# A change to a kernel

A Trainium2 kernel in raw Bass. Each change is traced through the code before it is run; then its result is given, and at the end why.

## The inputs

From the reference program:

~~~python
D_MODEL = 1024
BATCH = 1
SEQ = 256
DEPTH = 2
HEAD_DIM = 64
N_HEADS = D_MODEL // HEAD_DIM
SB_HEADS = N_HEADS // 4
DIL_HEADS = N_HEADS - SB_HEADS
DIL_PATTERNS = ((128, 1), (512, 4), (2048, 16))
DIL_GROUP_HEADS = DIL_HEADS // len(DIL_PATTERNS)
OUT_WIDTH = (SB_HEADS + DIL_GROUP_HEADS) * HEAD_DIM
BLOCK = 128
N_BUCKETS = 32
MAX_DISTANCE = 2048
D_FF = 2816
RWKV_HEAD = 64
RWKV_HEADS = D_MODEL // RWKV_HEAD
D_DECAY_LORA = 64
D_AAA_LORA = 64
D_GATE_LORA = 160
NORM_EPS = 1e-6
GN_EPS = 64e-5
NEG_INF = -1e30
N_EVEN = (DEPTH + 1) // 2
N_ODD = DEPTH // 2
D_PLE = 256
D_POOL = 512
D_CONV = D_MODEL - D_POOL
POOL_WINDOWS = (2, 4, 8, 16)
N_POOL_GROUPS = len(POOL_WINDOWS)
POOL_GROUP_DIM = D_POOL // N_POOL_GROUPS
CONV_WIDTH = 31
D_IN_PROJ = D_POOL + 2 * D_CONV
D_FF_DENSE = 2816
N_EXPERTS = 8
TOP_K = 2
D_FF_EXPERT = 3584
N_DENSE = (DEPTH + 1) // 2
N_MOE = DEPTH // 2
DEEPNORM_ALPHA = (2.0 * DEPTH) ** 0.25
DEEPNORM_BETA = (8.0 * DEPTH) ** -0.25
def setup_inputs(seed=0):
    out = dict(first_inputs(seed))
    for name, value in second_inputs(seed + 1).items():
        if name != "x":
            out[name + "_2"] = value
    return out
def setup_inputs(seed=0):
    import zlib
    import numpy as np
    out = dict(_drawn_inputs(seed))
    spreads = {}
    factors = {'attn_q_norm': 7.901,
     'attn_k_norm': 7.716,
     'rw_w1': 8.0,
     'rw_w2': 8.0,
     'rw_a2': 2.903,
     'rw_kk': 80.579,
     'rw_lnx_b': 8.0,
     'pool_scale_2': 23.347,
     'conv_b_2': 6.582,
     'conv_ln_g_2': 27.573,
     'conv_ln_b_2': 29.994}
    for name, (base, spread) in spreads.items():
        noise = np.random.default_rng([zlib.crc32(name.encode()), seed]).standard_normal(out[name].shape)
        drawn = base * np.exp(spread * noise) if base else spread * noise
        out[name] = __import__('jax').numpy.asarray(drawn.astype(out[name].dtype))
    for name, factor in factors.items():
        out[name] = (out[name] * factor).astype(out[name].dtype)
    return out
~~~

## The kernel

This version passes the check below. Parts that the changes do not touch are left out, as marked.

~~~python
from contextlib import ExitStack
import numpy as np
import concourse.bass as bass
from concourse import mybir
F32 = mybir.dt.float32
F32R = mybir.dt.float32r
ALU = mybir.AluOpType
ACT = mybir.ActivationFunctionType
AX_X = mybir.AxisListType.X
P = 128
D = 1024
T = 256
KT = D // P
# ... lines 14 to 72 left out
        at = CONST_AT[name]
# ... lines 74 to 86 left out
    before = (row < col).astype(np.float32)
# ... lines 88 to 163 left out
    def step(self, name):
        self.count += 1
        if self.counted:
            assert self.value[name] == self.count, (name, self.value[name], self.count)
        else:
            assert name not in self.value, name
            self.value[name] = self.count
        return self.semaphore, 1
    def at(self, name):
        return self.semaphore, self.value[name] if self.counted else 1
    def recount(self):
        self.count, self.counted = 0, True
class Uncounted:
    def silent(self, *args, **kwargs):
        return self
    matmul = transpose = activation = copy = mul = tensor_tensor = tensor_scalar = tensor_tensor_scan = silent
# ... lines 180 to 185 left out
        self.hidden = track(f"{name}_hidden_done")
        self.down = track(f"{name}_down_done")
class Kernel:
    def __init__(self, nc, ctx, dram, out):
# ... lines 190 to 205 left out
        source, scratch = sb_rounded("source", 2 * KT * T)
        self.source = source[:, 0:KT * T], source[:, KT * T:2 * KT * T]
        self.source_scratch = scratch[:, 0:KT * T], scratch[:, KT * T:2 * KT * T]
        self.source_pairs = source
        hidden_hi, self.hidden_scratch = sb_rounded("hidden_hi", 4 * T)
        self.hidden = hidden_hi, sb("hidden_lo", 4 * T, F32R)
        self.x = sb("x_T", KT * T)
        at = nc.sbuf_base
        self.xn = sb("normed_T", KT * T)
        other_hi = nc.alloc_sbuf_tensor_at("other_source_hi", [P, KT * T], F32R, offset=at)
        at = nc.sbuf_base
# ... lines 217 to 229 left out
        self.bank = [ctx.enter_context(nc.psum_tensor(f"bank{i}", [P, 512], F32)) for i in range(8)]
# ... lines 231 to 244 left out
        self.src_hi, self.src = track("source_hi_ready"), track("source_ready")
# ... lines 246 to 249 left out
        self.at_mm, self.at_act = track("attn_products_done"), track("attn_scalar_done")
# ... lines 251 to 272 left out
        self.unit = {(name, i): n for n, (name, i, _) in enumerate(stream)}
# ... lines 274 to 284 left out
        self.slot, self.landing, self.before = [], [], []
# ... lines 286 to 309 left out
        at = CONST_AT[name]
# ... lines 311 to 313 left out
    def raw_unit(self, name, i, rows=P, cols=UNIT):
        return self.raw_slots[self.slot[self.unit[name, i]]][0:rows, 0:cols]
    def weights(self, j):
        at = slice((j % HALVES) * HALF, (j % HALVES + 1) * HALF)
# ... lines 318 to 320 left out
def blk(tile, k, w=T):
    return tile[:, k * w:(k + 1) * w]
# ... lines 323 to 325 left out
def ahead(k, name, i, part, done, most=HALVES):
    n = k.unit[name, i]
    if part is None:
        before = [j for j, (m, _) in enumerate(k.halves) if m < n]
# ... lines 330 to 335 left out
def split_hi(k, name, i, part=None, most=HALVES):
    for j in ahead(k, name, i, part, k.hi_done, most):
# ... lines 338 to 343 left out
        k.act.copy(k.weights(j)[0], raw_half(k, j)).then_inc(k.w_hi_ready, 1)
        k.hi_done = j + 1
def split_lo(k, name, i, part=None, most=HALVES):
    for j in ahead(k, name, i, part, k.lo_done, most):
        hi, lo = k.weights(j)
        k.dve.wait_ge(k.w_hi_ready, j + 1)
        k.dve.tensor_tensor(lo, raw_half(k, j), hi.bitcast(F32), ALU.subtract).then_inc(k.w_ready, 1)
# ... lines 351 to 356 left out
def mm3(k, dst, w, at, src, src_at, start, stop, shared, moving_weights=False):
    for i, (a, b) in enumerate(((0, 0), (0, 1), (1, 0))):
        lhsT, rhs = (src[b][:, src_at], w[a][:, at]) if moving_weights else (w[a][:, at], src[b][:, src_at])
        ins = mm(k, dst, lhsT, rhs, start and i == 0, stop and i == 2, shared)
    return ins
def source_hi(k, fill, i, piece, width=T, src_hi=None):
    src_hi = src_hi or k.src_hi
    k.act.copy(blk(k.source[0], i, width), piece).then_inc(*src_hi.step((fill, i)))
def source_lo(k, fill, i, piece, width=T, src_hi=None, src=None):
    src_hi, src = src_hi or k.src_hi, src or k.src
    k.dve.wait_ge(*src_hi.at((fill, i)))
    k.dve.tensor_tensor(blk(k.source[1], i, width), piece, blk(k.source[0], i, width).bitcast(F32),
                        ALU.subtract).then_inc(*src.step((fill, i)))
# ... lines 370 to 399 left out
def centre_vector(k, f, z, n_k):
    k.dve.wait_ge(*k.norm_roots.at((f, "mean")))
    for i in range(n_k):
        k.dve.tensor_tensor(blk(z, i), blk(z, i), k.mean[:, :], ALU.subtract).then_inc(*k.normed.step((f, "centred", i)))
# ... lines 404 to 421 left out
    at = ROWS_AT[f]
    return k.arena[:, at:at + D], k.arena[:, at + D:at + 2 * D]
def norm_rows_load(k, f):
    at, (name, layer) = ROWS_AT[f], f
# ... lines 426 to 437 left out
def token_norm_vector(k, f, z, centred, ready, by_halves=False):
# ... lines 439 to 446 left out
    def scale(q):
        tt, c = divmod(q, 2)
        k.dve.wait_ge(*k.normed.at((f, "moments", tt)))
        k.dve.scalar_tensor_tensor(quarter(centred, q), z(q), n.mean[tt], quarter(gain, c), ALU.subtract, ALU.mult)\
# ... lines 451 to 509 left out
def turned_low_vector(k, fill, f, banks, bias, high, low, kt):
    k.dve.wait_ge(*k.src_hi.at((fill, kt | 1)))
    k.dve.scalar_tensor_tensor(low(kt), turned(k, banks, kt), k.col(bias, f[1] * KT + kt), high(kt).bitcast(F32),
                               ALU.add, ALU.subtract).then_inc(*k.src.step((fill, kt)))
# ... lines 514 to 524 left out
def split_x_scalar(k, fill, x_ready, f, src_hi=None):
    for i in range(KT):
        k.act.wait_ge(*x_ready.at((f, i)))
        source_hi(k, fill, i, blk(k.x, i), src_hi=src_hi)
def split_x_vector(k, fill, src_hi=None, src=None, residual=None):
    for i in range(KT):
        if residual is not None and i % (KT // 2) == 0:
            residual(range(i, i + KT // 2))
        source_lo(k, fill, i, blk(k.x, i), src_hi=src_hi, src=src)
def both_parts(k, bank, w, j, tiles, ready):
    for kt, at in tiles:
# ... lines 536 to 538 left out
    for kt, at in tiles:
# ... lines 540 to 543 left out
def ffn_tensor(k, f, tr, names, first, n, late=False):
    gate_name, up_name, down_name = names
    for i in range(n):
        banks = unit_banks(k, i)
        for part, name in ((0, gate_name), (1, up_name)):
            for s in range(2):
                j = k.half[name, first + i, s]
                k.pe.wait_ge(k.w_hi_ready, j + 1)
                for b in range(2):
# ... lines 553 to 556 left out
                    tiles = [(s * KT // 2 + k4, slice(k4 * CHUNK + b * P, k4 * CHUNK + (b + 1) * P)) for k4 in range(KT // 2)]
                    awaited = i == 0 and part == 0 and b == 0
                    ins = both_parts(k, banks[b][part], k.weights(j), j, tiles,
                                     lambda kt: k.pe.wait_ge(*k.src.at((f, kt))) if awaited else None)
# ... lines 561 to 578 left out
def down_tokens_tensor(k, f, tr, name, first, i, n, with_x=False):
    for b in range(2):
# ... lines 581 to 588 left out
        for q in range(4):
            tt, c = divmod(q, 2)
            at = (2 * (i % 2) + b) * T + tt * P
            ins = mm3(k, k.bank[q][:, :], k.weights(j), slice(c * WIDE, (c + 1) * WIDE), k.hidden, slice(at, at + P),
                      i == 0 and b == 0 and not with_x, False, True, True)
        ins.then_inc(k.w_read, 1)
def last_down_tokens_tensor(k, f, tr, name, u, i):
# ... lines 596 to 598 left out
    for q in range(4):
        tt, c = divmod(q, 2)
        for b in range(2):
            at = (2 * (i % 2) + b) * T + tt * P
            ins = mm3(k, k.bank[q][:, :], k.weights(halves[b]), slice(c * WIDE, (c + 1) * WIDE), k.hidden, slice(at, at + P),
                      False, b == 1, True, True)
        ins.then_inc(*tr.down.step((f, q)))
def down_tensor(k, f, tr, name, first, i, n):
    for b in range(2):
# ... lines 608 to 612 left out
        for c in range(KT):
            at = (2 * (i % 2) + b) * T
            ins = mm3(k, k.bank[c // 2][:, (c % 2) * T:(c % 2 + 1) * T], k.weights(j), slice(c * P, (c + 1) * P),
                      k.hidden, slice(at, at + T), i == 0 and b == 0 and c % 2 == 0, i == n - 1 and b == 1, True)
# ... lines 617 to 619 left out
def ffn_scalar(k, f, tr, names, first, n, late=False):
# ... lines 621 to 626 left out
    def low(i, b, tile, part):
        bank = unit_banks(k, i)[b][part]
        k.act.copy(blk(tile, 2 * (i % 2) + b), bank[:, T:2 * T]).then_inc(*tr.gates.step((f, i, b, ("gate", "up")[part])))
    for i in range(n):
# ... lines 631 to 645 left out
        for b in range(2):
# ... lines 647 to 650 left out
            k.act.copy(blk(k.hidden[0], j), blk(k.act_buf, j)).then_inc(*tr.gates.step((f, i, b, "hi")))
# ... lines 652 to 658 left out
def ffn_vector(k, f, tr, names, first, n, late=False):
# ... lines 660 to 669 left out
    for i in range(n):
# ... lines 671 to 693 left out
        for b in range(2):
            j = 2 * (i % 2) + b
            k.dve.wait_ge(*tr.gates.at((f, i, b, "hi")))
            k.dve.tensor_tensor(blk(k.hidden[1], j), blk(k.act_buf, j), blk(k.hidden[0], j).bitcast(F32), ALU.subtract)\
# ... lines 698 to 723 left out
def half_ffn_scalar(k, which, before):
    f = f"half{which}"
    for i in range(KT):
# ... lines 727 to 735 left out
        k.act.activation(ffn_source(k, 0, i), blk(k.x, i), ACT.Copy,
                         scale=k.col("ffn_norm", which * KT + i)).then_inc(*k.src_hi.step((f, i)))
# ... lines 738 to 745 left out
def half_ffn_vector(k, which, residual=None):
    f = f"half{which}"
    for i in range(KT):
        if residual is not None and i in (0, KT // 2):
# ... lines 750 to 754 left out
        k.dve.wait_ge(*k.src_hi.at((f, i)))
        k.dve.scalar_tensor_tensor(ffn_source(k, 1, i), blk(k.x, i), k.col("ffn_norm", which * KT + i),
                                   ffn_source(k, 0, i).bitcast(F32), ALU.mult, ALU.subtract)\
            .then_inc(*k.src.step((f, i)))
# ... lines 759 to 769 left out
def project_tensor(k, name, i, bank, fill=None, tokens_first=False, between=None, blocks=1):
    for s in range(2):
        jh = k.half[name, i, s]
        k.pe.wait_ge(k.w_ready, jh + 1)
        for j in range(2):
            for k4 in range(KT // 2):
                kt = s * KT // 2 + k4
                if fill is not None and j == 0:
                    k.pe.wait_ge(*k.src.at((fill, kt // blocks)))
                at, src_at = slice(k4 * CHUNK + j * P, k4 * CHUNK + (j + 1) * P), slice(kt * T, (kt + 1) * T)
                if tokens_first:
                    at = slice(k4 * CHUNK, (k4 + 1) * CHUNK)
                    src_at = slice(kt * T + j * P, kt * T + (j + 1) * P)
                ins = mm3(k, k.bank[bank][:, j * T:(j + 1) * T], k.weights(jh), at, k.source, src_at,
# ... lines 784 to 787 left out
class AttentionTiles:
    def __init__(self, k):
        A = KT * T
        self.Q, self.K, self.V = k.arena[:, 0:A], k.arena[:, A:2 * A], k.arena[:, 2 * A:3 * A]
        at = 3 * A
# ... lines 793 to 798 left out
        self.merged = k.arena[:, at:at + 4 * T]
# ... lines 800 to 805 left out
    def unit(self, i):
        tile, block = (self.Q, 2 * (i - 2)) if i < 6 else (self.K, 2 * (i - 5))
        return tile[:, block * T:(block + 2) * T]
    def norm_tiles(self, i):
        return [self.work[:, (2 * (i - 3) + j) % 4 * 2 * T:((2 * (i - 3) + j) % 4 + 1) * 2 * T] for j in range(2)]
    def task(self, j, tt):
        return self.slot[2 * (j % 2) + 1 - tt]
NORM_AFTER = {5: (3, 4), 6: (5,), 7: (6,), 8: (7,), 9: (8,)}
BY_TOKENS = (2, 9, 10, 11)
# ... lines 815 to 821 stand in the diff
    return i - 4 if i < 6 else i - 2
def task_banks(k, j, tt):
    return [k.bank[b] for b in TASK_BANKS[j % 2, tt]]
def attention_tensor(k):
    a = AttentionTiles(k)
    for i in range(12):
        if i >= 4:
            n = unit_before(i)
            k.pe.wait_ge(*(k.at_dve if n < 2 else k.at_act).at(("unit", n)))
# ... lines 831 to 847 left out
            for h in range(SB_HEADS):
                stick_values_tensor(k, a, h)
        if i == 10:
            dilated_logits_tensor(k, a, 0)
    dilated_turn_tensor(k, a, 0)
    attention_out_tensor(k, 0, 0, range(0, 4))
    dilated_values_tensor(k, a, 0)
# ... lines 855 to 862 stand in the diff
    for tt in range(TT):
        k.pe.wait_ge(*k.at_act.at(("values", 2, tt)))
    for s in range(2):
        attention_out_tensor(k, 0, s, range(4, KT))
    dilated_values_tensor(k, a, 3)
    for s in range(2):
        attention_out_tensor(k, 1, s, range(KT))
# ... lines 870 to 880 stand in the diff
        ins.then_inc(k.w_read, 1)
def token_sums_tensor(k):
    bank = k.bank[SUMS_BANK]
    k.pe.wait_ge(*k.square_sum.at(("attn", 1)))
    mm(k, bank[:, 0:T], k.con("ones"), blk(k.sq, 0), True, True)
    for tt in range(TT):
        ins = mm(k, bank[:, T + tt:T + tt + 1], k.sq[:, tt * P:(tt + 1) * P], k.con("ones")[:, 0:1], True, True)
    ins.then_inc(*k.norm_sums.step(("attn", "square")))
def stick_scores_tensor(k, a, h):
    rows, block, bank = slice(HEAD * (h % 2), HEAD * (h % 2) + HEAD), h // 2, k.bank[h]
    k.pe.wait_ge(*k.at_dve.at(("unit", 1)))
# ... lines 892 to 897 left out
    bank, plus, between = k.bank[h], a.slot[h][:, N_LOGIT:2 * N_LOGIT], a.slot[h][:, 2 * N_LOGIT:3 * N_LOGIT]
# ... lines 899 to 904 left out
def stick_values_tensor(k, a, h):
    rows, bank, wt = slice(HEAD * (h % 2), HEAD * (h % 2) + HEAD), k.bank[h], a.slot[h][:, 3 * N_LOGIT:4 * N_LOGIT]
    k.pe.wait_ge(*k.at_act.at(("unit", 2)))
    k.pe.wait_ge(*k.at_dve.at(("weights", h)))
    mm(k, bank[rows, 0:T], a.V[:, h * HEAD:(h + 1) * HEAD], wt[:, 0:T], True, False, True)
    mm(k, bank[rows, P:T], a.V[:, D + h * HEAD:D + (h + 1) * HEAD], wt[:, T:N_LOGIT], False, True, True)\
        .then_inc(*k.at_mm.step(("stick_values", h)))
def dilated_logits_tensor(k, a, j):
    rows = slice(HEAD * (j % 2), HEAD * (j % 2) + HEAD)
    if j == 0:
        k.pe.wait_ge(*k.at_dve.at(("normed", 8)))
        k.pe.wait_ge(*k.at_act.at(("stick_values", SB_HEADS - 1)))
    for tt in (1, 0):
        n_keys = P * (tt + 1)
        per_bank = min(N_GROUPS, 512 // n_keys)
        if j >= 2:
            k.pe.wait_ge(*k.at_act.at(("values", j - 2, tt)))
# ... lines 922 to 937 left out
def dilated_values_tensor(k, a, j):
    rows = slice(HEAD * (j % 2), HEAD * (j % 2) + HEAD)
    for tt in (1, 0):
        n, pt = N_GROUPS * (tt + 1), a.task(j, tt)[:, N_GROUPS * T:2 * N_GROUPS * T]
        k.pe.wait_ge(*k.at_act.at(("turned", j, tt, (n - 1) // 4)))
        for p in range(n):
            g, s_tile = p // (tt + 1), p % (tt + 1)
            head = SB_HEADS + GROUP_HEADS * g + j
            ins = mm(k, task_banks(k, j, tt)[0][rows, 0:P],
# ... lines 947 to 952 stand in the diff
def attention_scalar(k):
    a = AttentionTiles(k)
    for i in range(KT):
        k.act.wait_ge(*k.x_added.at(("half0", i)))
        k.act.activation(blk(k.source[0], i), blk(k.x, i), ACT.Copy, scale=k.col("mix_norm", i))\
            .then_inc(*k.src_hi.step(("attn", i)))
    squares_scalar(k, "attn", k.x, KT, lambda i: None)
    k.act.mul(a.minus, k.con("ident"), -1.0).then_inc(*k.at_act.step("minus"))
    for i in range(12):
        split_hi(k, "attn_w_in", i, 0)
        if i == 3:
            for h in range(SB_HEADS):
                soft = a.slot[h][:, 0:N_LOGIT]
                k.act.wait_ge(*k.at_act.at(("exp", h)))
                k.act.activation(soft, soft, ACT.Ln, bias=k.con("one"), scale=1.0).then_inc(*k.at_act.step(("ln", h)))
# ... lines 968 to 974 left out
        bank = k.bank[unit_bank(i)]
        if i in BY_TOKENS:
# ... lines 977 to 983 left out
            ins.then_inc(*k.at_act.step(("unit", i)))
        elif i >= 2:
            k.act.wait_ge(*k.taken("attn_w_in", i))
            k.act.copy(a.unit(i), bank[:, :])
            if i >= 7:
                k.act.wait_ge(*k.at_mm.at(("head_sum", i - 4)))
            k.act.activation(head_square(k, i), bank[:, :], ACT.Square).then_inc(*k.at_act.step(("unit", i)))
        if i == 2:
            for h in range(SB_HEADS):
                soft = a.slot[h][:, 0:N_LOGIT]
                k.act.wait_ge(*k.at_mm.at(("stick", h)))
                k.act.activation(soft, k.bank[h][:, 0:N_LOGIT], ACT.Abs).then_inc(*k.at_act.step(("abs", h)))
            for h in range(SB_HEADS):
                soft = a.slot[h][:, 0:N_LOGIT]
                k.act.wait_ge(*k.at_act.at(("abs", h)))
                k.act.activation(soft, soft, ACT.Exp, scale=-1.0).then_inc(*k.at_act.step(("exp", h)))
        if i == 4:
            for h in range(SB_HEADS):
                k.act.wait_ge(*k.at_mm.at(("after", h)))
                k.act.activation(a.slot[h][:, 3 * N_LOGIT:4 * N_LOGIT], k.bank[h][:, 0:N_LOGIT], ACT.Exp)\
                    .then_inc(*k.at_act.step(("weights", h)))
        for u in NORM_AFTER.get(i, ()):
# ... lines 1006 to 1009 left out
            k.act.activation(first, k.bank[6 + u % 2][:, :], ACT.Abs_reciprocal_sqrt, scale=1.0 / HEAD)\
                .then_inc(*k.at_act.step(("first", u)))
            k.act.wait_ge(*k.at_act.at(("first", u)))
            k.act.activation(square, first, ACT.Square).then_inc(*k.at_act.step(("root", u)))
        if i == 5:
            for h in range(SB_HEADS):
                rows = slice(HEAD * (h % 2), HEAD * (h % 2) + HEAD)
# ... lines 1017 to 1025 stand in the diff
            dilated_exp_scalar(k, a, j + 1)
        rows = slice(HEAD * (j % 2), HEAD * (j % 2) + HEAD)
        for tt in (1, 0):
            at = (2 + j // 2) * T + tt * P
            k.act.wait_ge(*k.at_mm.at(("values", j, tt)))
            k.act.copy(a.merged[rows, at:at + P], task_banks(k, j, tt)[0][rows, 0:P])\
# ... lines 1032 to 1038 stand in the diff
    for tt in (1, 0):
        width, w4 = N_GROUPS * P * (tt + 1), a.task(j, tt)
        small = w4[:, 2 * N_GROUPS * T:2 * N_GROUPS * T + 4]
        k.act.wait_ge(*k.at_dve.at(("least", j, tt)))
        k.act.activation(w4[:, 0:width], w4[:, 0:width], ACT.Exp, bias=small[:, 1:2], scale=1.0,
                         accum_out=small[:, 2:3]).then_inc(*k.at_act.step(("exp", j, tt)))
def dilated_turn_scalar(k, a, j):
    for tt in (1, 0):
        n, pt = N_GROUPS * (tt + 1), a.task(j, tt)[:, N_GROUPS * T:2 * N_GROUPS * T]
        for p0 in range(0, n, 4):
            m = min(4, n - p0)
            k.act.wait_ge(*k.at_mm.at(("turned", j, tt, p0 // 4)))
            k.act.copy(pt[:, p0 * P:(p0 + m) * P], task_banks(k, j, tt)[p0 // 4][:, 0:m * P])\
                .then_inc(*k.at_act.step(("turned", j, tt, p0 // 4)))
def attention_vector(k):
    a = AttentionTiles(k)
    for i in range(KT):
        if i % (KT // 2) == 0:
            half_ffn_residual(k, 0, range(i, i + KT // 2))
        k.dve.wait_ge(*k.src_hi.at(("attn", i)))
        k.dve.scalar_tensor_tensor(blk(k.source[1], i), blk(k.x, i), k.col("mix_norm", i),
                                   blk(k.source[0], i).bitcast(F32), ALU.mult, ALU.subtract)\
            .then_inc(*k.src.step(("attn", i)))
    for i in range(12):
        split_lo(k, "attn_w_in", i, 0)
        if i == 3:
            k.dve.wait_ge(k.tables_landed, 48)
            for h in range(SB_HEADS):
                soft, plus, between = (a.slot[h][:, n * N_LOGIT:(n + 1) * N_LOGIT] for n in range(3))
                k.dve.wait_ge(*k.at_act.at(("ln", h)))
# ... lines 1069 to 1073 left out
                k.dve.scalar_tensor_tensor(between, plus, -1.0, a.smask, ALU.mult, ALU.mult)\
                    .then_inc(*k.at_dve.step(("between", h)))
        if i == 5:
            for h in range(SB_HEADS):
                wt = a.slot[h][:, 3 * N_LOGIT:4 * N_LOGIT]
                k.dve.wait_ge(*k.at_act.at(("weights", h)))
                k.dve.tensor_tensor(wt, wt, a.smask, ALU.mult).then_inc(*k.at_dve.step(("weights", h)))
        if i == 11:
# ... lines 1082 to 1087 stand in the diff
            k.dve.reciprocal(a.rstd_of_token, a.std_of_token).then_inc(*k.normed.step(("attn", "rstd_of_token")))
            for u, tile in ((0, a.Q), (1, a.K)):
                for b in range(2):
                    ins = k.dve.scalar_tensor_tensor(blk(tile, b), blk(k.bank[unit_bank(u)], b), SCALE if u == 0 else 1.0,
                                                     k.rstd[:, :], ALU.mult, ALU.mult)
                ins.then_inc(*k.at_dve.step(("unit", u)))
            k.dve.scalar_tensor_tensor(a.least_square, k.std[:, :], 1e-6, k.std[:, :], ALU.mult, ALU.mult)\
                .then_inc(*k.normed.step(("attn", "least_square")))
        for u in NORM_AFTER.get(i, ()):
            first, square = a.norm_tiles(u)
            unit = a.unit(u)
            k.dve.wait_ge(*k.at_act.at(("root", u)))
            k.dve.scalar_tensor_tensor(square, k.bank[6 + u % 2][:, :], -0.5 / HEAD, square, ALU.mult, ALU.mult)\
                .then_inc(*k.at_dve.step(("step", u)))
            k.dve.wait_ge(*k.at_dve.at(("step", u)))
            k.dve.scalar_tensor_tensor(first, square, 1.5, first, ALU.add, ALU.mult).then_inc(*k.at_dve.step(("root", u)))
            k.dve.wait_ge(*k.at_dve.at(("root", u)))
            k.dve.scalar_tensor_tensor(unit, unit, k.col("attn_q_norm" if u < 6 else "attn_k_norm"), first, ALU.mult,
# ... lines 1106 to 1120 stand in the diff
    for c in blocks:
        if c == KT - 2:
            k.dve.wait_ge(*k.taken("attn_w_out", 1))
        elif c % 2 == 0:
            k.dve.wait_ge(*k.at_mm.at(("out", c // 2)))
        k.dve.scalar_tensor_tensor(blk(k.x, c), k.bank[OUT_BANKS[c // 2]][:, (c % 2) * T:(c % 2 + 1) * T], 1.0, blk(k.x, c),
                                   ALU.mult, ALU.add).then_inc(*k.x_added.step(("attn", c)))
# ... lines 1128 to 1144 left out
def dilated_share_vector(k, a, j):
    for tt in (1, 0):
        width, w4 = N_GROUPS * P * (tt + 1), a.task(j, tt)
        small = w4[:, 2 * N_GROUPS * T:2 * N_GROUPS * T + 4]
        k.dve.wait_ge(*k.at_act.at(("exp", j, tt)))
# ... lines 1150 to 1153 left out
def attention_gpsimd(k):
# ... lines 1155 to 1166 left out
    for u in range(3, 9):
        square = head_square(k, u).rearrange("p (b t) -> p b t", b=2)
        least = a.least_square.rearrange("p (o t) -> p o t", o=1).to_broadcast([P, 2, T])
        k.pool.wait_ge(*k.at_act.at(("unit", u)))
# ... lines 1171 to 1180 left out
        at = 9 * A
# ... lines 1182 to 1209 left out
def claim_bank(k, use):
    n = RW_USES.index(use)
    if n >= 4:
        earlier = RW_USES[n - 4]
        if earlier[0] == "inv":
            k.pe.wait_ge(*k.rw_pre_dve.at(("unit", earlier[1])))
# ... lines 1216 to 1226 left out
def rwkv_project_tensor(k, t, use, name, u, which):
    w = k.raw_unit(name, u)
    k.pe.wait_ge(*k.landed(k.unit[name, u]))
    bank = claim_bank(k, (use, u))
# ... lines 1231 to 1241 left out
    bank = claim_bank(k, ("norm", u))
# ... lines 1243 to 1247 left out
    bank = claim_bank(k, ("inv", u))
# ... lines 1249 to 1253 left out
    bank = claim_bank(k, ("bonus", u))
# ... lines 1255 to 1258 left out
    bank = claim_bank(k, ("turn", u))
# ... lines 1260 to 1265 left out
def gate_out_tensor(k, t):
    w = k.raw_unit("gate_out", 0)
    k.pe.wait_ge(*k.landed(k.unit["gate_out", 0]))
    k.pe.wait_ge(*k.rw_act.at(("gate_in", 0)))
    for c in range(0, KT, 2):
        bank = claim_bank(k, ("gate", c // 2))
# ... lines 1272 to 1278 left out
def wo_tensor(k, t, u, blocks):
    w = k.raw_unit("rw_wo", u)
    if 0 in blocks:
        k.pe.wait_ge(*k.landed(k.unit["rw_wo", u]))
# ... lines 1283 to 1315 left out
def rwkv_tensor(k):
# ... lines 1317 to 1320 left out
    k.pe.wait_ge(*k.landed(k.unit["lora_in", 0]))
# ... lines 1322 to 1329 left out
    k.pe.wait_ge(*k.landed(k.unit["lora_out", 0]))
# ... lines 1331 to 1362 left out
def values_scalar(k, t, u):
# ... lines 1364 to 1366 left out
    k.act.copy(t.v[u % 2], use_bank(k, ("V", u))[:, :]).then_inc(*k.rw_act.step(("V", u)))
def turned_scalar(k, t, u):
    k.act.wait_ge(*k.rw_mm.at(("turn", u)))
    k.act.copy(unit_of(t.VN, u), use_bank(k, ("turn", u))[:, :]).then_inc(*k.rw_act.step(("turn", u)))
def keys_scalar(k, t, u):
    k.act.wait_ge(*k.raw_taken.at(("rw_wk", u)))
    k.act.copy(unit_of(t.kx, u), use_bank(k, ("K", u))[:, :]).then_inc(*k.rw_act.step(("K", u)))
# ... lines 1374 to 1379 left out
def rate_scalar(k, t, u):
    k.act.wait_ge(*k.raw_taken.at(("rw_wr", u)))
    k.act.copy(unit_of(t.r, u), use_bank(k, ("R", u))[:, :]).then_inc(*k.rw_act.step(("R", u)))
def gate_scalar(k, t, c):
    k.act.wait_ge(*(k.raw_taken.at(("gate_out", 0)) if c == 3 else k.rw_mm.at(("gate", c))))
    k.act.copy(unit_of(t.g, c), use_bank(k, ("gate", c))[:, :]).then_inc(*k.rw_act.step(("gate", c)))
# ... lines 1386 to 1388 left out
    at = 64 + which * KT + kt
# ... lines 1390 to 1399 left out
        k.act.activation(blk(t.xm[which], kt), blk(k.xn, kt), ACT.Copy, scale=kept_share(k, which, kt))\
# ... lines 1401 to 1480 left out
def key_scaled_vector(k, t, u):
    dve, ve = k.dve, k.rw_pre_dve
    dve.wait_ge(*k.rw_mm.at(("inv", u)))
    dve.tensor_tensor(t.kk, t.kk, use_bank(k, ("inv", u))[:, :], ALU.mult).then_inc(*ve.step(("unit", u)))
    dve.wait_ge(*ve.at(("unit", u)))
# ... lines 1486 to 1516 left out
def rwkv_vector(k):
# ... lines 1518 to 1538 left out
    for u in range(UNITS):
# ... lines 1540 to 1544 left out
        dve.tensor_tensor(unit_of(t.ld, u), unit_of(t.cum, u), unit_of(t.ld, u), ALU.subtract)\
# ... lines 1546 to 1548 left out
    for step in (key_inverse_vector, key_scaled_vector, decayed_vector, rate_key_vector, rate_grown_vector, key_shrunk_vector):
# ... lines 1550 to 1588 left out
def part(i):
    return slice(i * HEAD, (i + 1) * HEAD)
# ... lines 1591 to 1597 left out
        at = 4 * N_MAT * C
# ... lines 1599 to 1604 left out
        self.S = [t.states[:, (slot * 4 + i) * HEAD:(slot * 4 + i + 1) * HEAD] for i in range(4)]
# ... lines 1606 to 1612 left out
def chunk_columns(s, c):
    return slice(s * P + c * C, s * P + (c + 1) * C)
# ... lines 1615 to 1618 left out
def pair_tensor(k, t, kt, slot):
# ... lines 1620 to 1626 left out
    for s in range(TT):
        for i, src in enumerate((z.bt, z.kt_)):
            for h, c in QUADRANTS:
                at = (2 * s + i) * P
                mm(k, z.b[h][part(c), at:at + P].rearrange("p (w t) -> p w t", w=2), src[part(h), chunk_columns(s, c)],
# ... lines 1632 to 1646 left out
    for li, size in enumerate(LEVELS):
# ... lines 1648 to 1662 left out
        elif 1 < li < 4:
            dst, src = (("BH", z.bt), ("KH", z.kt_))[li - 2]
            pe.wait_ge(*g.at((kt, dst)))
            for s in range(TT):
                ins = pe.transpose(b1[:, s * P:(s + 1) * P], src[:, s * P:(s + 1) * P], ident)
# ... lines 1668 to 1729 left out
def pair_scalar(k, t, kt, slot):
# ... lines 1731 to 1737 left out
    for li, size in enumerate(LEVELS):
        act.wait_ge(*p.at((kt, "x", li)))
        act.copy(half_columns(z.X[li], size, 0), dense(b0[:, 0:N_MAT * C // 2], size)).then_inc(*a.step((kt, "X", li)))
        if 0 < li < 4:
            name, dst = (("Xs", z.Xs), ("BH", z.BH), ("KH", z.KH))[li - 1]
            act.wait_ge(*p.at((kt, name)))
            act.copy(dst, b1[:, 0:T]).then_inc(*a.step((kt, name)))
        yield
        yield
    for n in range(4):
# ... lines 1748 to 1751 left out
        act.copy(z.U[part(c), s * P:(s + 1) * P], b1[part(c), 0:P]).then_inc(*a.step((kt, "U", n)))
        yield
        if n == 0:
            act.wait_ge(*p.at((kt, "S", 1)))
            act.copy(z.S[1], b0[:, 0:HEAD]).then_inc(*a.step((kt, "S", 1)))
        if n == 3:
            act.wait_ge(*p.at((kt, "y_states")))
            act.copy(z.y, b0[:, 0:T]).then_inc(*a.step((kt, "y")))
# ... lines 1760 to 1783 left out
        for to, at, mask in ((z.Ti, 0, 8), (z.TiT, P, 2)):
# ... lines 1785 to 1790 left out
    earlier = finish_vector(k, t, kt - PAIRS, slot) if kt >= PAIRS else None
# ... lines 1792 to 1854 left out
def pair_gpsimd(k, t, kt, slot):
# ... lines 1856 to 1859 left out
    def hat(src, name):
        src3 = src.rearrange("p (c t) -> p c t", t=C)
# ... lines 1862 to 1878 left out
    at = ARENA - 4 * TE_TAPS * P
# ... lines 1880 to 1888 left out
        at = 0
# ... lines 1890 to 1918 left out
def mixer_tensor(k, layer):
# ... lines 1920 to 1926 left out
    k.pe.wait_ge(*k.landed(k.unit["pool_w_2", layer]))
# ... lines 1928 to 1952 left out
    for half in range(2):
        j = k.half["conv_pw_2", layer, half]
        k.pe.wait_ge(k.w_ready, j + 1)
        for c in range(4):
            for k2 in range(2):
                kt = 2 * half + k2
                if c == 0:
                    k.pe.wait_ge(*k.src.at((f, kt)))
                at = k2 * 512 + c * P
                ins = mm3(k, k.bank[6 + c // 2][:, (c % 2) * T:(c % 2 + 1) * T], k.weights(j), slice(at, at + P),
                          k.source, slice((4 + kt) * T, (5 + kt) * T), kt == 0 and c % 2 == 0, kt == 3, True)
# ... lines 1964 to 1970 left out
    k.pe.wait_ge(*k.src.at((("point", layer), 1)))
    for q in range(4):
        tt, c = divmod(q, 2)
        for s in range(2):
            at = (6 + s) * T + tt * P
            ins = mm3(k, k.bank[q][:, :], k.weights(halves[s]), slice(c * WIDE, (c + 1) * WIDE), k.source, slice(at, at + P),
# ... lines 1977 to 1980 left out
def mixer_out_tensor(k, layer, v, s, fill):
    j, kt = k.half["w_out_2", 4 * layer + v, s], 2 * v + s
    k.pe.wait_ge(k.w_ready, j + 1)
    k.pe.wait_ge(*k.src.at((fill, 3 if v < 2 else 0)))
    for q in range(4):
        tt, c = divmod(q, 2)
        at = kt * T + tt * P
        ins = mm3(k, k.bank[q][:, :], k.weights(j), slice(c * WIDE, (c + 1) * WIDE), k.source, slice(at, at + P),
                  kt == 0, False, True, True)
    ins.then_inc(k.w_read, 1)
def mixer_scalar(k, layer):
# ... lines 1992 to 1999 left out
    for q, u in enumerate(IN_ORDER):
        split_both(split_hi, k, "w_in_2", 6 * layer + u)
        bank, two = k.bank[4 + q % 4], slice(2 * (u % 2) * T, 2 * (u % 2) * T + 2 * T)
        k.act.wait_ge(*k.taken("w_in_2", 6 * layer + u))
        if u < 2:
            k.act.wait_ge(*k.mix_pool.at((layer, "zeroed")))
            ins = k.act.copy(t.up[:, 2 * u:2 * u + 2, PAD_POOL:UP], bank[:, :].rearrange("p (g t) -> p g t", g=2))
        elif u < 4:
            ins = k.act.copy(t.val[:, two], bank[:, :])
# ... lines 2009 to 2012 left out
    for g in range(4):
        k.act.wait_ge(*(k.mix_mm.at((layer, "pool", g)) if g < 3 else k.raw_taken.at(("pool_w_2", layer))))
        k.act.activation(blk(k.source[0], g), k.bank[g][:, 0:T], ACT.Copy, scale=k.col("pool_scale_2", layer * 4 + g))\
            .then_inc(*k.src_hi.step((("pool", layer), g)))
# ... lines 2017 to 2024 left out
    for g in range(4):
        k.act.wait_ge(*k.mix_dve.at((layer, "scaled", g)))
        k.act.activation(blk(t.y, g), blk(t.y, g), ACT.Silu, bias=k.col("conv_ln_b_2", layer * 4 + g), scale=1.0)\
            .then_inc(*k.mix_act.step((layer, "silu", g)))
        k.act.wait_ge(*k.mix_act.at((layer, "silu", g)))
        k.act.copy(blk(k.source[0], 4 + g), blk(t.y, g)).then_inc(*k.src_hi.step((f, g)))
    split_hi(k, "w_out_2", 4 * layer + 1, 1)
    split_both(split_hi, k, "conv_pw_2", layer)
    for u in range(2):
        k.act.wait_ge(*(k.mix_mm.at((layer, "point")) if u == 0 else k.taken("conv_pw_2", layer)))
        k.act.copy(blk(k.source[0], 2 + u, 2 * T), k.bank[6 + u][:, :]).then_inc(*k.src_hi.step((("point", layer), u)))
    split_both(split_hi, k, "w_out_2", 4 * layer + 2)
    k.act.wait_ge(k.p_landed, 16 * (layer + 1))
    k.act.copy(k.p_parts[0], p_tile(k)).then_inc(*k.src_hi.step(("p", layer)))
# ... lines 2039 to 2044 left out
    if layer == 0:
        token_turned_scalar(k, f, LN1_BANKS, "ln1_b_2", lambda i: ffn_source(k, 0, i), lambda i: k.src_hi.step(("dense", i)))
# ... lines 2047 to 2068 left out
def mixer_vector(k, layer):
# ... lines 2070 to 2086 left out
    for g in range(4):
        k.dve.wait_ge(*k.src_hi.at((("pool", layer), g)))
        k.dve.scalar_tensor_tensor(blk(k.source[1], g), k.bank[g][:, 0:T], k.col("pool_scale_2", layer * 4 + g),
                                   blk(k.source[0], g).bitcast(F32), ALU.mult, ALU.subtract)\
            .then_inc(*k.src.step((("pool", layer), g)))
# ... lines 2092 to 2107 left out
    for g in range(4):
        k.dve.wait_ge(*k.src_hi.at((f, g)))
        k.dve.tensor_tensor(blk(k.source[1], 4 + g), blk(t.y, g), blk(k.source[0], 4 + g).bitcast(F32), ALU.subtract)\
            .then_inc(*k.src.step((f, g)))
# ... lines 2112 to 2116 left out
    k.dve.wait_ge(*k.src_hi.at(("p", layer)))
    k.dve.tensor_tensor(k.p_parts[1], p_tile(k), k.p_parts[0].bitcast(F32), ALU.subtract).then_inc(*k.src.step(("p", layer)))
# ... lines 2119 to 2127 left out
def source_lo_wide(k, fill, i, at, piece):
    k.dve.wait_ge(*k.src_hi.at((fill, i)))
    k.dve.tensor_tensor(blk(k.source[1], at, 2 * T), piece, blk(k.source[0], at, 2 * T).bitcast(F32), ALU.subtract)\
        .then_inc(*k.src.step((fill, i)))
def mixer_gpsimd(k, layer):
# ... lines 2133 to 2157 left out
    k.pool.tensor_tensor(t.dd, t.dd, t.up[:, :, PAD_POOL:UP], ALU.subtract).then_inc(*k.mix_pool.step((layer, "dd")))
# ... lines 2159 to 2168 left out
def per_layer_input_tensor(k, layer, s, taken):
    j = k.half["ple_w_2", layer, s]
    k.pe.wait_ge(k.w_ready, j + 1)
    k.pe.wait_ge(*k.src.at(("p", layer)))
    for q in range(4):
        tt, c = divmod(q, 2)
        at = s * T + tt * P
        ins = mm3(k, k.bank[PLE_BANKS[layer][q]][:, :], k.weights(j), slice(c * WIDE, (c + 1) * WIDE), k.p_parts,
                  slice(at, at + P), s == 0, s == 1, True, True)
    if taken:
        ins.then_inc(k.w_read, taken)
def gate_products_tensor(k, layer, u, s, tt):
    c, j, ins = u // 2, k.half["ple_gate_w_2", 4 * layer + u, s], None
    for k2 in range(2):
        kt = 4 * (u % 2) + 2 * s + k2
        at = kt * T + tt * P
        ins = mm3(k, k.bank[GATE_BANKS[layer][2 * tt + c]][:, :], k.weights(j), slice(k2 * WIDE, (k2 + 1) * WIDE), k.source,
                  slice(at, at + P), kt == 0, kt == KT - 1, True, True)
    return ins
def per_layer_tensor(k, layer):
    f = ("ln2", layer)
    token_norm_tensor(k, f, (dense_z, moe_z)[layer](k), gate_turn_banks(layer))
    for u in range(3):
        for s in range(2):
            k.pe.wait_ge(k.w_ready, k.half["ple_gate_w_2", 4 * layer + u, s] + 1)
            if u < 2:
                k.pe.wait_ge(*k.src.at((f, 3 if u == 0 else 5 + 2 * s)))
# ... lines 2196 to 2219 left out
def per_layer_scalar(k, layer):
# ... lines 2221 to 2227 left out
    token_turned_scalar(k, f, banks, "ln2_b_2", lambda i: blk(k.source[0], i), lambda i: k.src_hi.step((f, i)))
# ... lines 2229 to 2239 left out
    if layer == 0:
        for pair in range(KT // 2):
            k.act.wait_ge(*k.mix_mm.at(("x", pair)))
            k.act.copy(blk(k.source[0], pair, 2 * T), k.bank[banks[pair]][:, :]).then_inc(*k.src_hi.step((("mix", 1), pair)))
def per_layer_vector(k, layer):
# ... lines 2245 to 2250 left out
        at = lambda q: 2 * (q % 2) + q // 2
        token_norm_vector(k, f, lambda q: k.bank[SUM_BANKS[at(q)]][:, :], z, lambda q: k.dve.wait_ge(k.moe_summed, at(q) + 1), True)
    for kt in range(KT):
        turned_low_vector(k, f, f, banks, "ln2_b_2", lambda i: blk(k.source[0], i), lambda i: blk(k.source[1], i), kt)
# ... lines 2255 to 2277 left out
class MoeTiles:
    def __init__(self, k):
# ... lines 2280 to 2286 left out
        self.earlier, self.ramp = k.arena[:, 4352:4352 + P], k.arena[:, 4352 + P:4352 + 2 * P]
# ... lines 2288 to 2292 left out
        self.tokens = [k.source, k.other_source]
# ... lines 2294 to 2306 left out
    at = PARAM_AT["router_w_2"]
# ... lines 2308 to 2314 left out
    ones, bank = k.con("ones"), k.bank[4]
# ... lines 2316 to 2322 left out
def route_scalar(k):
    t = MoeTiles(k)
    for q in range(4):
        k.act.wait_ge(*k.x_normed.at((("ln1", 1), q)))
        k.act.copy(quarter(t.x_own[0], q), quarter(k.x, q)).then_inc(*k.own_act.step(("x", q)))
# ... lines 2328 to 2331 left out
def route_vector(k, tile_limit):
# ... lines 2333 to 2351 left out
    k.dve.tensor_tensor(dif, m2, m1, ALU.subtract).then_inc(*k.route_dve.step("difference"))
# ... lines 2353 to 2382 left out
def either(k, engine, begin, all_way, own_way, begin_inside=False):
    before, steps_before = (k.hi_done, k.lo_done), k.own_mm.count
# ... lines 2385 to 2398 left out
    after = k.hi_done, k.lo_done
# ... lines 2400 to 2407 left out
def all_products_tensor(k, i):
    tr = k.all
    banks = [k.bank[4 + 2 * (i % 2)], k.bank[5 + 2 * (i % 2)]]
    for q in range(4):
        j = k.half[EXPERT_IN, 2 * i + q // 2, q % 2]
        k.pe.wait_ge(k.w_ready, j + 1)
        for b in range(2):
            if q == 0 and i >= 2:
                k.pe.wait_ge(*tr.hidden.at(("all", i - 2, b, "bank")))
            for k2 in range(2):
# ... lines 2418 to 2420 left out
                for part in range(2):
                    at = k2 * 2 * CHUNK + part * CHUNK + b * P
                    ins = mm3(k, banks[b][:, part * T:(part + 1) * T], k.weights(j), slice(at, at + P), k.source,
                              slice(kt * T, (kt + 1) * T), kt == 0 and part == 0, kt == KT - 1, True)
# ... lines 2425 to 2455 left out
def all_scalar(k):
# ... lines 2457 to 2459 left out
    k.act.copy(t.gT, k.bank[6][0:E, 0:T]).then_inc(*k.spread_act.step("turned"))
    for e in range(0, E, 2):
        k.act.wait_ge(*k.spread_mm.at(e))
        k.act.copy(t.wide[:, e * T:(e + 2) * T], k.bank[4 + e // 2 % 2][:, :]).then_inc(*k.spread_act.step(e))
    norm_rows_load(k, ("ln2", 1))
    for i in range(KT):
        source_hi(k, "all", i, blk(k.sq, i), src_hi=k.all_src_hi)
    n = E * EXPERT_UNITS
    tr = k.all
    for i in range(n):
        for u in (2 * i, 2 * i + 1):
            split_both(split_hi, k, EXPERT_IN, u)
        for b in range(2):
# ... lines 2473 to 2481 left out
            k.act.copy(blk(k.hidden[0], j), piece).then_inc(*tr.gates.step(("all", i, b, "hi")))
# ... lines 2483 to 2486 left out
def all_vector(k):
    t = MoeTiles(k)
    k.dve.wait_ge(*k.own_dve.at(("gathered", 0, 3)))
    for i in range(KT):
        source_lo(k, "all", i, blk(k.sq, i), src_hi=k.all_src_hi, src=k.all_src)
# ... lines 2492 to 2494 left out
    for i in range(n):
        for u in (2 * i, 2 * i + 1):
            split_both(split_lo, k, EXPERT_IN, u)
        for b in range(2):
# ... lines 2499 to 2506 left out
            k.dve.tensor_tensor(blk(k.hidden[1], j), piece, blk(k.hidden[0], j).bitcast(F32), ALU.subtract)\
# ... lines 2508 to 2537 left out
def own_x_vector(k, t, q):
    k.dve.wait_ge(*k.own_act.at(("x", q)))
    k.dve.tensor_tensor(quarter(t.x_own[1], q), quarter(k.x, q), quarter(t.x_own[0], q).bitcast(F32), ALU.subtract)\
# ... lines 2541 to 2567 left out
        bank, at = banks.next(sc.at(("back", e))), e % 2 * P
# ... lines 2569 to 2574 left out
def own_gather_scalar(k, t, p, spare):
# ... lines 2576 to 2578 left out
    for i in range(4):
        spare += 1
        k.act.wait_ge(*mt.at(("gathered", p, i, 0)))
        k.act.copy(blk(t.tokens[p % 2][0], i, 2 * T), k.bank[6 + spare % 2][:, :]).then_inc(*sc.step(("gathered", p, i)))
    for e in (2 * p, 2 * p + 1):
        spare += 1
        k.act.wait_ge(*mt.at(("back", e)))
        bank = k.bank[6 + spare % 2]
        k.act.copy(t.own_gate[e % 4], bank[:, T:T + 1])
        k.act.copy(t.back[e % 4], bank[:, 0:T]).then_inc(*sc.step(("back", e)))
    return spare
def own_pick_vector(k, t, p):
# ... lines 2591 to 2595 left out
    for tt in range(TT):
        for e in (2 * p, 2 * p + 1):
            at, c = tt * T + e % 2 * P, slice(tt * E + e, tt * E + e + 1)
# ... lines 2599 to 2608 left out
def own_tensor(k):
# ... lines 2610 to 2614 left out
    def products(n, part):
        e, i = divmod(n, EXPERT_UNITS)
        bank = k.bank[4 + n % 2]
        for s in range(2):
# ... lines 2619 to 2623 left out
            for k2 in range(2):
                kt = 4 * part + 2 * s + k2
                at = kt * T + e % 2 * P
                ins = mm3(k, bank[:, :], k.weights(j), slice(k2 * 2 * CHUNK, (k2 + 1) * 2 * CHUNK),
                          t.tokens[e // 2 % 2], slice(at, at + P), kt == 0, kt == KT - 1, False, True)
# ... lines 2629 to 2631 left out
        bank = spare_bank(ve.at(("hidden", n)))
# ... lines 2633 to 2635 left out
    def down(n):
        e, i = divmod(n, EXPERT_UNITS)
        y0 = 2 * (e % 2)
        for s in range(2):
# ... lines 2640 to 2644 left out
            for c in range(2):
                at = n % 2 * T + s * P
                ins = mm3(k, k.bank[y0 + c][:, :], k.weights(j), slice(c * 512, (c + 1) * 512), k.hidden,
                          slice(at, at + P), i == 0 and s == 0, i == EXPERT_UNITS - 1 and s == 1, True, True)
            ins.then_inc(k.w_read, 1)
    def last_down():
# ... lines 2651 to 2653 left out
        for c in range(2):
            for s in range(2):
                at = last % 2 * T + s * P
                ins = mm3(k, k.bank[2 * ((E - 1) % 2) + c][:, :], k.weights(halves[s]), slice(c * 512, (c + 1) * 512),
                          k.hidden, slice(at, at + P), False, s == 1, True, True)
            ins.then_inc(*mt.step(f"y{c}"))
    def last_scatter():
        e, before = E - 1, SCATTER_AFTER[E - 1] - 1
# ... lines 2662 to 2676 left out
        bank, group = spare_bank(ve.at(("z", g, u))), SCATTERED[g]
# ... lines 2678 to 2706 left out
def own_scalar(k):
# ... lines 2708 to 2710 left out
    def turn(n, spare):
# ... lines 2712 to 2715 left out
        k.act.copy(blk(k.hidden[0], n % 2), k.bank[6 + spare % 2][:, 0:T]).then_inc(*sc.step(("hidden", n)))
# ... lines 2717 to 2754 left out
def own_vector(k):
# ... lines 2756 to 2758 left out
    def turn(n, spare):
        spare += 1
        k.dve.wait_ge(*sc.at(("hidden", n)))
        k.dve.tensor_tensor(blk(k.hidden[1], n % 2), k.bank[6 + spare % 2][:, 0:T],
                            blk(k.hidden[0], n % 2).bitcast(F32), ALU.subtract).then_inc(*ve.step(("hidden", n)))
        return spare
    def y_low(e, c):
        q, at = e % 2, slice(c * 512, (c + 1) * 512)
        k.dve.wait_ge(*sc.at(("y", e, c)))
        k.dve.scalar_tensor_tensor(t.y_own[q][1][:, at], k.bank[2 * q + c][:, :], t.own_gate[e % 4],
                                   t.y_own[q][0][:, at].bitcast(F32), ALU.mult, ALU.subtract)\
# ... lines 2770 to 2821 left out
def scalar_program(k):
# ... lines 2823 to 2830 left out
    k.act.copy(k.std[:, 0:1], k.mean[:, 0:1])
# ... lines 2832 to 2878 left out
def sync_program(k):
    for n, (name, i, _) in enumerate(k.stream):
# ... lines 2881 to 2892 left out
        src = k.dram[name][i]
        rows, cols = src.shape
        if n == 0:
            k.sp.dma_start(k.raw_slots[0][:, 0:HALF], src[:, 0:HALF]).then_inc(k.first_landed, 16)
            k.sp.dma_start(k.raw_slots[0][:, HALF:UNIT], src[:, HALF:UNIT]).then_inc(k.slot_landed[0], 16)
            continue
        k.sp.dma_start(k.raw_slots[k.slot[n]][0:rows, 0:cols], src).then_inc(k.slot_landed[k.slot[n]], 16)
# ... lines 2900 to 2969 left out
def kernel(**inputs):
# ... lines 2971 to 2974 left out
    dram = {name: nc.dram_tensor(f"in_{name}", a.shape, mybir.dt.from_np(a.dtype), kind="ExternalInput").ap()
# ... lines 2976 to 2980 left out
~~~

## The check

Each version is built for the chip and then run in the instruction-level simulator with its race detector on. The run must end, and the outputs must be finite and agree with the reference within bounds. A version can fail by a data race, a semaphore race, a deadlock, NaN or inf, wrong values, a read of memory that it has not written, or a refusal by the build. The simulator fills memory that was never written with NaN and refuses most reads of bytes that still belong to an earlier tile. The race detector takes semaphore waits and drains, with what follows from them, as order. Queue order serves between TensorE's matmuls and transposes, except in the row-tile case below; on another engine it does not order a compute instruction's write after an earlier compute instruction's read, whatever the distance. It also counts as data races, when nothing orders them, two engines on one PSUM bank and 32-partition quadrant, reads included; two matmuls from different row tiles of one tiling mode into one bank and quadrant; and two Pool instructions in which different Q7 cores both read or both write the same 16 partitions, the cores being counted from each operand's start partition. A wait on an engine's compute instruction covers its earlier compute instructions. Most reads of SBUF or PSUM bytes last written under another tensor's name are refused, padding included.

## Change 1, to the kernel above

~~~diff
--- before.py
+++ after.py
@@ -815,7 +815,6 @@
 SUMS_BANK = 3
 TASK_BANKS = {(0, 1): (0, 1), (0, 0): (2,), (1, 1): (6, 7), (1, 0): (3,)}
 OUT_BANKS = (4, 5, 0, 1)
-MERGED_AT = KT // 2
 def unit_bank(i):
     return 4 + (i if i < 4 else i % 2)
 def unit_before(i):
@@ -855,8 +854,8 @@
     dilated_turn_tensor(k, a, 1)
     dilated_logits_tensor(k, a, 2)
     dilated_values_tensor(k, a, 1)
+    attention_out_tensor(k, 0, 1, range(0, 4))
     dilated_logits_tensor(k, a, 3)
-    attention_out_tensor(k, 0, 1, range(0, 4))
     dilated_turn_tensor(k, a, 2)
     dilated_values_tensor(k, a, 2)
     dilated_turn_tensor(k, a, 3)
@@ -870,11 +869,11 @@
 def attention_out_tensor(k, u, s, blocks):
     j = k.half["attn_w_out", u, s]
     k.pe.wait_ge(k.w_ready, j + 1)
-    k.pe.wait_ge(*k.src.at(("merged", MERGED_AT + 2 * u + s)))
-    at = slice((MERGED_AT + 2 * u + s) * T, (MERGED_AT + 2 * u + s + 1) * T)
+    k.pe.wait_ge(*k.src.at(("merged", 2 * u + s)))
+    at = slice((2 * u + s) * T, (2 * u + s + 1) * T)
     for c in blocks:
         ins = mm3(k, k.bank[OUT_BANKS[c // 2]][:, (c % 2) * T:(c % 2 + 1) * T], k.weights(j), slice(c * P, (c + 1) * P),
-                  k.source, at, u == 0 and s == 0 and c % 2 == 0, u == 1 and s == 1, True)
+                  k.hidden, at, u == 0 and s == 0 and c % 2 == 0, u == 1 and s == 1, True)
         if u == 1 and s == 1 and c % 2 and c < KT - 1:
             ins.then_inc(*k.at_mm.step(("out", c // 2)))
     if KT - 1 in blocks:
@@ -947,6 +946,12 @@
                      a.V[:, s_tile * D + head * HEAD:s_tile * D + (head + 1) * HEAD], pt[:, p * P:(p + 1) * P],
                      p == 0, p == n - 1)
         ins.then_inc(*k.at_mm.step(("values", j, tt)))
+def merged_hi_scalar(k, a, i):
+    k.act.copy(blk(k.hidden[0], i), blk(a.merged, i)).then_inc(*k.src_hi.step(("merged", i)))
+def merged_lo_vector(k, a, i):
+    k.dve.wait_ge(*k.src_hi.at(("merged", i)))
+    k.dve.tensor_tensor(blk(k.hidden[1], i), blk(a.merged, i), blk(k.hidden[0], i).bitcast(F32), ALU.subtract)\
+        .then_inc(*k.src.step(("merged", i)))
 def head_square(k, u):
     i = (u - 3) % 4
     return k.sq[:, i * 2 * T:(i + 1) * 2 * T]
@@ -1017,9 +1022,10 @@
                 k.act.wait_ge(*k.at_mm.at(("stick_values", h)))
                 k.act.copy(a.merged[rows, h // 2 * T:(h // 2 + 1) * T], k.bank[h][rows, 0:T])\
                     .then_inc(*k.at_act.step(("stick_values", h)))
-    for i in range(2):
-        k.act.wait_ge(*k.at_act.at(("stick_values", 2 * i + 1)))
-        source_hi(k, "merged", MERGED_AT + i, blk(a.merged, i))
+        if i == 9:
+            for h in range(2):
+                k.act.wait_ge(*k.at_act.at(("stick_values", 2 * h + 1)))
+                merged_hi_scalar(k, a, h)
     for j in range(GROUP_HEADS):
         dilated_turn_scalar(k, a, j)
         if j + 1 < GROUP_HEADS:
@@ -1032,7 +1038,7 @@
                 .then_inc(*k.at_act.step(("values", j, tt)))
         if j % 2:
             k.act.wait_ge(*k.at_act.at(("values", j, 0)))
-            source_hi(k, "merged", MERGED_AT + 2 + j // 2, blk(a.merged, 2 + j // 2))
+            merged_hi_scalar(k, a, 2 + j // 2)
     for u in range(2):
         split_both(split_hi, k, "attn_w_out", u)
 def dilated_exp_scalar(k, a, j):
@@ -1082,6 +1088,9 @@
             k.dve.wait_ge(*k.at_pool.at("bias"))
             dilated_logits_vector(k, a, 0)
         split_lo(k, "attn_w_in", i, 1)
+        if i == 10:
+            for h in range(2):
+                merged_lo_vector(k, a, h)
         if i == 1:
             root_vector(k, "attn")
             k.dve.wait_ge(*k.norm_roots.at(("attn", "std_of_token")))
@@ -1106,15 +1115,13 @@
                                        ALU.mult).then_inc(*k.at_dve.step(("normed", u)))
     dilated_share_vector(k, a, 0)
     dilated_logits_vector(k, a, 1)
-    for i in range(2):
-        source_lo(k, "merged", MERGED_AT + i, blk(a.merged, i))
     dilated_share_vector(k, a, 1)
     dilated_logits_vector(k, a, 2)
     dilated_share_vector(k, a, 2)
     dilated_logits_vector(k, a, 3)
-    source_lo(k, "merged", MERGED_AT + 2, blk(a.merged, 2))
+    merged_lo_vector(k, a, 2)
     dilated_share_vector(k, a, 3)
-    source_lo(k, "merged", MERGED_AT + 3, blk(a.merged, 3))
+    merged_lo_vector(k, a, 3)
     split_both(split_lo, k, "attn_w_out", 0)
     split_lo(k, "attn_w_out", 1, 0)
 def attention_residual(k, blocks):
~~~

### Trace

1. The diff in order.
 - `MERGED_AT` (4) is removed.
 - On TensorE, `attention_out_tensor(k, 0, 1, range(0, 4))` moves ahead of `dilated_logits_tensor(k, a, 3)`; banks 4, 5.
 - `attention_out_tensor` waits on `("merged", 2*u+s)` and reads `k.hidden` columns `(2u+s)*T` instead of `k.source` blocks 4 to 7.
 - `merged_hi_scalar` and `merged_lo_vector` are new: hidden[0], hidden[1], tracks `src_hi`, `src`.
 - ScalarE makes high parts 0, 1 at the end of trip i=9; parts 2, 3 keep their place.
 - VectorE makes low parts 0, 1 in trip i=10; parts 2, 3 keep their place.

2. Shapes. `hidden_hi` is allocated with 4*T = 1024 columns and `hidden_lo` with 4*T under F32R. Index 2u+s gives 0, 1, 2, 3, so the slices are 0:256, 256:512, 512:768 and 768:1024. The last ends exactly at 1024. `a.merged` is `arena[:, at:at + 4 * T]`, so `blk(a.merged, 3)` is in range too. No bytes are added.

3. Operands. The copy writes hidden[0] in F32R from SBUF, and the subtraction reads `blk(k.hidden[0], i).bitcast(F32)` and writes hidden[1]. That is the form `ffn_scalar` and `ffn_vector` use on the same tiles with the same split. `mm3` takes `src[b][:, src_at]` from the tuple, a moving operand of 256 columns into half a bank. The half-bank output is 256 fp32, within the 512 that the Trainium skill (PSUM) gives one bank. TensorE reads the bytes under the names ScalarE and VectorE wrote.

4. Does the name change leave a waiter behind? Steps are now `("merged", 0..3)` on both tracks, and the only printed consumers, `merged_lo_vector` and `attention_out_tensor`, use the same four names. ScalarE order on `src_hi` is attn 0..7 (8 increments), then merged 0, 1, 2, 3 as increments 9 to 12 of this stage. VectorE order on `src` is the same. Each track here is raised by one engine. Projection waits ask only for `("attn", kt)`, so an earlier merged increment cannot stand in for a missing attn increment: all eight attn steps precede it. `step` asserts the count, and producer order is fixed. Closed.

5. Is `a.merged` complete at ScalarE i=9? Inside `if i == 5`, ScalarE copies h=0..3: heads 0, 1 into block 0, rows 0:64 and 64:128; heads 2, 3 into block 1. At i=9, h=0 waits `("stick_values", 1)` and h=1 waits `("stick_values", 3)`. A wait on a compute instruction covers that engine's earlier compute instructions, so both halves of each block are written. Blocks 2 and 3 are handled after `("values", j, 0)` for j=1 and 3; tt runs 1 then 0, so step 0 is the later one. Block 2 holds values of j=0, 1 and block 3 those of j=2, 3, matching `(2 + j // 2) * T`.

6. Can VectorE at i=10 wait for something that waits for it? Its wait is for ScalarE's merged 0, 1 at the end of trip 9. ScalarE reaches there after `NORM_AFTER[9]`, unit 8, whose first and root steps need TensorE's head sum, not VectorE trip 10. The stick_values waits were met at trip 5. The copies themselves depend on nothing newer. VectorE trip 9 does not wait for trip 10 either. No cycle closes.

7. Are older readers of hidden finished? Last users are the first half FFN: TensorE down products read both parts, VectorE reads the high part. ScalarE starts attention with `k.act.wait_ge(*k.x_added.at(("half0", i)))`, i up to 7; those additions are VectorE instructions consuming finished down sums. VectorE itself runs `half_ffn_residual` in its attention loop before i=10. So both writers stand behind the old TensorE reads. The first trip (block 0) and last (block 3) share that closure.

8. Who overwrites hidden afterwards? The second half FFN writes hidden[0] on ScalarE and hidden[1] on VectorE. `attention_residual` waits `taken("attn_w_out", 1)` for c=6, which follows TensorE's last out product, then raises `x_added ("attn", c)`. The half1 source needs the new x, and its gate products need that source, so both writes fall after the reads. VectorE's read of hidden[0] in merged_lo 3 precedes the attn additions on its own queue, and those completions cover it.

9. The moved TensorE call. Old order: logits 3, out(0,1), turn 2. New: values 1, out(0,1), logits 3, turn 2. It needs `w_ready` for half (attn_w_out, 0, 1). VectorE's printed `split_both(split_lo, k, "attn_w_out", 0)` stands after share 3, which needs exp 3. Could out(0,1) now block logits 3, hence share 3, hence the split? The old order tests this: ScalarE exp 3 follows `dilated_turn_scalar(k, a, 2)`, which waits for TensorE turn 2, which already followed out(0,1). Were the low half made only after share 3, the old order would already be a cycle. So it is made earlier, by splits running ahead in the input loop; the deciding lines of `ahead` are left out. VectorE's place between logits 3 and share 3, which the old order does not test, holds no printed split. The suspicion closes on the dependency chain.

10. Other conditions of the moved call. It waits merged 1, made by VectorE at i=10, well before. It writes banks 4, 5 (c=0..3), opened by out(0,0) with start true for c=0, 2; out(0,1) has s=1, so start is false and it accumulates. Logits 3 uses task banks 6, 7 and 3, disjoint from 4, 5. Only TensorE touches 4, 5 in between. Later `attention_out_tensor(k, 0, s, range(4, KT))` still comes after `("values", 2, tt)` for banks 0, 1.

11. Does attention itself place a tile in hidden? `hidden_hi` has a float32 alias, `hidden_scratch`, and lines 793 to 798 and 800 to 805 of `AttentionTiles` are left out. The printed tiles Q, K, V and merged are in the arena, and head squares are in `k.sq`. No printed line writes the alias in this stage; the unseen lines cannot be decided.

12. Weighing. No printed path gives a race, cycle or wrong operand. The riskiest new access is ScalarE's early write of hidden[0] at trip 9, closed by the `x_added ("half0", i)` waits; the moved product is next, closed by the turn 2 chain. The residual doubt is an unseen use of the scratch alias. The forecast is that the version passes.

Verdict before the run: it passes the check (chance of passing: 83 in 100).

### Result

The version failed with a data race.

~~~text
PsumBankConflict: PSUM bank conflict (core 0): PE WRITE(bank5) and the earlier Activation READ(bank5) both use PSUM bank 5, partitions 0-31, and nothing orders them: the earlier instruction is Activation instruction #279 and engine PE is only synchronized with Activation instructions through #277.
Prior Instruction I-33185 : ACT Activation out=[dt.float32@arena_set+5888:[[23296, 128], [1, 256]]] in=[dt.float32@bank5_set+256:[[512, 128], [1, 256]], 0, dt.float32@mean_set+3:[[256, 128], [1, 1]], 0] func=ActivationFunctionType.Copy  update:S[attn_scalar_done]++1
Current Instruction I-2236 :  PE Matmult out=[dt.float32@bank5_set:[[512, 128], [1, 256]]] in=[dt.float32r@hidden_hi_set:[[1024, 128], [1, 256]], dt.float32r@weights_hi_set+2304:[[4096, 128], [1, 128]]] start_tensor_calc=True stop_tensor_calc=False tile_size=(128, 128) tile_position=(0, 0) 
~~~

## Trying a fix

TensorE opens bank5 with start set, reading hidden: `attention_out_tensor(k, 0, 0, range(0, 4))` at c=2. Activation #279 copies bank5 columns 256 to 511 to arena+5888. With A = 2048, V starts at 4096; 5888 is 4096 + 1024 + 768, the second token tile of unit 11, whose `unit_bank(11)` is 5. TensorE is synchronized only through #277. Before the change, its `("merged", 4)` wait followed a ScalarE copy made after the input loop and so covered unit 11. Moving that high copy under `if i == 9` removed this cover. The first output product into bank5 needs ScalarE's `("unit", 11)` step, which also covers unit 10's earlier read of bank4. Waiting for it before the call keeps the early merged parts; the later products into these banks stand behind it in TensorE's queue.

~~~diff
--- before.py
+++ after.py
@@ -850,4 +850,5 @@
             dilated_logits_tensor(k, a, 0)
     dilated_turn_tensor(k, a, 0)
+    k.pe.wait_ge(*k.at_act.at(("unit", 11)))
     attention_out_tensor(k, 0, 0, range(0, 4))
     dilated_values_tensor(k, a, 0)
~~~

The new wait puts #279 and the copies before it ahead of the first writes to bank4 and bank5. ScalarE's trip 11 needs input products that TensorE has already issued, and its turned copies come after the loop, so no printed path forms a cycle. No increment or storage is added. The remaining risk is another ordering that the late merged copy supplied, or a left-out use of the hidden alias; neither shows in the printed lines, so passing is likely. Chance of passing: 88 in 100.

The patched version passed the check.

The pass confirms that the reported pair is ordered; the patched version was not run on a chip. The wait cures the fault and keeps the early merged parts. Standing before c=0, it also holds the bank 4 products, which need only unit 10's copies, until unit 11's copies finish. Making merged part 0 after the input loop again would restore the old cover, but give up its early preparation.

## Why change 1 failed

The rule is in the message and in the Trainium skill (PSUM): a TensorE write and a ScalarE read may not meet in one bank and quadrant. Before the change only the late place of the merged copies protected unit 11's V copies. A chip would be exposed to `PSUM_COLLISION` and wrong reads. The c=3 products, which follow with no wait between, could also overwrite columns 256 to 511 before #279 has copied them.

The trace in hindsight. Step 10 was incomplete. It says "It writes banks 4, 5 (c=0..3), opened by out(0,0) with start true" and "Only TensorE touches 4, 5 in between", yet it never asked who last read those banks before out(0,0) opened them. The second sentence is false as well: nothing orders #279 before out(0,0), so ScalarE's read of bank 5 may fall after the opening. The step examined the moved call; the endangered call is the unmoved out(0,0), whose wait had become weaker.

Printed lines gave the question its answer: `unit_bank` places the last two input units, and BY_TOKENS gives their copies to ScalarE. The turn ahead of the product is no substitute for the lost cover. Its exp 0 must be issued before `dilated_turn_scalar(k, a, 0)`, the first printed statement after the loop. It therefore lies inside the loop, and no printed place for it follows the trip 11 copy.

Steps 4 to 6 checked that the earlier merged increments were safe for their own data, but not what the late ones had also covered. Step 12 says "No printed path gives a race, cycle or wrong operand", which is false, because the weakened wait of out(0,0) is such a path. It also ranked the hidden write riskiest, which was wrong. The patched version leaves that write where the change put it and passes.

To carry over. When a producer is moved earlier on its engine, list every consumer that waits on its increment and check which accesses by that engine, PSUM evacuations above all, the late increment had covered for the memory that the consumer and the instructions behind it touch. Each that conflicts needs another wait that still orders it.
